# A change to a kernel

A Trainium2 kernel in raw Bass. Each change is traced through the code before it is run; then its result is given, and at the end why.

## The inputs

From the reference program:

~~~python
D_MODEL = 1024
BATCH = 1
SEQ = 512
DEPTH = 1
CHUNK = 64
BAND_PREV = 8
BAND = (BAND_PREV + 1) * CHUNK
REL_CLIP = 256
N_REL = REL_CLIP + CHUNK
W_A = D_MODEL // 2
HEAD_A = 64
H_A = W_A // HEAD_A
W_B = D_MODEL // 2
HEAD_B = 64
H_B = W_B // HEAD_B
DECAY_LORA = 64
A_LORA = 64
GATE_LORA = 128
D_FF = 4 * D_MODEL
ATT_COLS = 3 * W_A
RWKV_COLS = 3 * W_B + DECAY_LORA + A_LORA + GATE_LORA
GATE_COLS = 2 * D_MODEL
IN_COLS = ATT_COLS + RWKV_COLS + GATE_COLS
RMS_EPS = 1e-6
GN_EPS = HEAD_B * 1e-5
NEG_INF = -1e30
DEPTH_2 = 2
N_EVEN = (DEPTH_2 + 1) // 2
N_ODD = DEPTH_2 // 2
MIX_WIDTH = D_MODEL
HALF = MIX_WIDTH // 2
ML_HEADS = 4
ML_HD = HALF // ML_HEADS
ML_CHUNK = 64
FOX_HEADS = 8
FOX_HD = HALF // FOX_HEADS
FOX_QBLOCK = 128
SSM_HEADDIM = 64
SSM_HEADS = HALF // SSM_HEADDIM
SSM_GROUPS = 2
SSM_HPG = SSM_HEADS // SSM_GROUPS
SSM_STATE = 128
SSM_CONV = 4
SSM_CHUNK = 128
SSM_CONV_CH = HALF + 2 * SSM_GROUPS * SSM_STATE
POOL_WINDOWS = (2, 4, 8, 16)
FFN_CONV = 3
def setup_inputs(seed=0):
    out = dict(first_inputs(seed))
    for name, value in second_inputs(seed + 1).items():
        if name != "x":
            out[name + "_2"] = value
    return out
def setup_inputs(seed=0):
    import zlib
    import numpy as np
    out = dict(_drawn_inputs(seed))
    spreads = {}
    factors = {'ev_ml_norm_2': 8.0,
     'od_conv_b_2': 8.0,
     'od_d_skip_2': 8.0,
     'od_ssm_norm_2': 8.0,
     'od_pool_b_2': 8.0,
     'od_pool_scale_2': 2.824,
     'ffn_conv_b_2': 6.562}
    for name, (base, spread) in spreads.items():
        noise = np.random.default_rng([zlib.crc32(name.encode()), seed]).standard_normal(out[name].shape)
        drawn = base * np.exp(spread * noise) if base else spread * noise
        out[name] = __import__('jax').numpy.asarray(drawn.astype(out[name].dtype))
    for name, factor in factors.items():
        out[name] = (out[name] * factor).astype(out[name].dtype)
    return out
~~~

## The kernel

This version passes the check below. Parts that the changes do not touch are left out, as marked.

~~~python
from contextlib import ExitStack
import numpy as np
import concourse.bass as bass
from concourse import mybir
F32 = mybir.dt.float32
F32R = mybir.dt.float32r
BF16 = mybir.dt.bfloat16
I32 = mybir.dt.int32
ALU = mybir.AluOpType
ACT = mybir.ActivationFunctionType
AX_X = mybir.AxisListType.X
P = 128
T = 512
NT = T // P
D = 1024
KD = D // P
HALF = D // 2
KH = HALF // P
HEADS = 8
HD = 64
# ... lines 21 to 27 left out
RMS_EPS = 1e-6
LN_EPS = 1e-5
GN_EPS = HD * 1e-5
ALPHA = 4.0 ** 0.25
WINDOWS = (2, 4, 8, 16)
RWKV_ORDER = (12, 13, 4, 5, 6, 7, 0, 1, 2, 3, 8, 9, 10, 11)
# ... lines 34 to 38 left out
VECTORS = [("pre_mix_g", 8), ("gate_bias", 16), ("shift_mu", 14), ("w0", 4), ("a0", 4), ("k_k", 4),
# ... lines 40 to 45 left out
CONSTANTS = [("ident", 128), ("flip", 128), ("same_head", 128), ("levels", 128 * LEVELS), ("level0_t", 128),
             ("mask4", 512), ("diag_qk", 128), ("diag_st", 128), ("inv_count", 64), ("eps", 3)]
def columns(spec):
    at, out = 0, {}
# ... lines 50 to 55 left out
        self.sem, self.base = sem, 0
    def at(self, n):
        return self.base + n
    def close(self, n):
        self.base += n
class Chain:
    def __init__(self, sem):
        self.sem, self.n = sem, 0
# ... lines 64 to 67 left out
    def link(self, eng, ins):
        eng.wait_ge(self.sem, self.mark(ins))
# ... lines 70 to 73 left out
        self.block, self.loaded, self.highs, self.lows, self.used = 0, 0, 0, 0, 0
# ... lines 75 to 81 left out
    def free(self, ins, signal=None, n=0):
# ... lines 83 to 118 left out
    def close(self):
        for signal, n in self.counts:
            signal.close(n)
def network(nc, x_t, vectors, constants, rel_rev, stream, bias_line, out_t, upto=None):
    n_units = stream.shape[0]
    ctx = ExitStack()
    with ctx:
        def sb(name, shape, dt=F32):
# ... lines 127 to 148 left out
        col = sb("col", [P, 128])
        ident_h = sb("ident_h", [P, P], BF16)
        diag_qk_h = sb("diag_qk_h", [P, P], BF16)
# ... lines 152 to 154 left out
        def v(name, i=0, n=1, rows=P):
            a = vec_cols[name][0] + i
            return vec[0:rows, a:a + n]
# ... lines 158 to 160 left out
        ident = c("ident")
        eps_of = {RMS_EPS: c("eps", 0, 1), LN_EPS: c("eps", 1, 1), GN_EPS: c("eps", 2, 1)}
        one = ones[:, 0:1]
        dve_chain = Chain(sem("dve_chain"))
# ... lines 165 to 171 left out
        tile_read = Signal(sem("tile_read"))
        act_out = Signal(sem("act_out"))
        act_out2 = Signal(sem("act_out2"))
        dve_out = Signal(sem("dve_out"))
        dve_out2 = Signal(sem("dve_out2"))
        dve_out3 = Signal(sem("dve_out3"))
        high_out = Signal(sem("high_out"))
        low_out = Signal(sem("low_out"))
        pe_out = Signal(sem("pe_out"))
        pe_out2 = Signal(sem("pe_out2"))
        pe_out3 = Signal(sem("pe_out3"))
# ... lines 183 to 190 left out
        side_pe, side_act, side_dve = Signal(sem("side_pe")), Signal(sem("side_act")), Signal(sem("side_dve"))
        V, S, TE, G = nc.vector, nc.scalar, nc.tensor, nc.gpsimd
        def bank(b, a=0, n=T, rows=slice(0, P)):
            return ps[rows, b, a:a + n]
# ... lines 195 to 223 left out
        def product(pe, n_tiles, n_k, rhs, before=None, beside=None):
# ... lines 225 to 235 left out
        def weight_programs(block, act=True, before=None):
            u0 = wts.lows
            @block.sync
            def _(sp):
                wts.load(sp)
            @block.gpsimd
            def _(pool):
                if before is not None:
                    wts.subtract_low(pool, G, u0 + 1)
                    before.pool(pool)
                wts.subtract_low(pool, G)
            if act:
                @block.scalar
                def _(a):
                    wts.round_high(a, S)
# ... lines 251 to 267 left out
        def norm(src, groups, mean_of, eps, gain, out, sums, centre=False, bias=None, add_to=None, sq0=0,
# ... lines 269 to 277 left out
            with nc.Block() as block:
# ... lines 279 to 292 left out
                def _(act):
# ... lines 294 to 301 left out
                    for n, (g, t) in enumerate(order):
# ... lines 303 to 307 left out
                        if split is not None:
                            S.activation(split[:, 0, t, :], final(t), ACT.Identity,
                                         bias=0.0 if bias is None else bias(t)).then_inc(high_out.sem, 1)
# ... lines 311 to 341 left out
                    def _(pool):
                        if add_to is not None:
                            for t in range(1, KD, 2):
                                pool.wait_ge(dve_out2.sem, dve_out2.at(t + 1))
                                G.tensor_tensor(add_to(t), add_to(t), scaled(t), ALU.add).then_inc(pe_out2.sem, 1)
                        if split is not None:
                            for n in range(KD - 3):
                                wait_halves(pool, n)
                                subtract(G, n)
# ... lines 351 to 364 left out
        def wt(a):
            return lambda t: w[:, a + t, :]
# ... lines 367 to 369 left out
        def factor_pe(pe, squares, n, sums=(), dve_n=1):
# ... lines 371 to 382 left out
        def factor_act(act, n_pe, eps, centre=False, n_dve=0):
# ... lines 384 to 386 left out
            else:
                act.wait_ge(norm_pe.sem, norm_pe.at(n_pe))
                S.activation(col[:, 8:12], bank(SUMS, 4, 4), ACT.Sqrt, scale=1.0 / D,
                             bias=eps_of[eps]).then_inc(norm_act.sem, 1)
        def factor_dve(dve, n_act, centre=False):
            mean, var, r = col[:, 0:4], col[:, 4:8], col[:, 8:12]
# ... lines 393 to 527 left out
        def layer_norm(name, layer, split=True):
            def pe(p):
                factor_pe(p, (w[:, SQ_SUM, :], w[:, LAST_SQ, :]), 0, sums=(w[:, X_SUM, :], xt(KD - 1)), dve_n=2)
            def act(a):
                factor_act(a, 0, LN_EPS, centre=True, n_dve=1)
                for t in range(KD):
# ... lines 534 to 537 left out
                    S.activation(xt(t), xt(t), ACT.Identity, scale=g, bias=b).then_inc(norm_act.sem, 1)
            def dve(d):
                factor_dve(d, 1, centre=True)
                d.wait_ge(norm_pe.sem, norm_pe.at(2))
                in_pairs(d, lambda t: V.tensor_tensor(xt(t), xt(t), bank(FACTOR), ALU.mult),
                         lambda t: V.tensor_tensor(xt(t), xt(t), bank(MEAN), ALU.add).then_inc(norm_dve.sem, 1))
# ... lines 544 to 552 left out
        def to_token_major(jobs, scaled=None):
            n_banks = 4 * len(jobs)
            with nc.Block() as block:
                @block.tensor
                def _(pe):
                    for n in range(n_banks):
                        src = jobs[n // 4][0]
                        if n >= 4:
                            pe.wait_ge(tile_read.sem, tile_read.at(n - 3))
                        for t in range(4):
                            ins = TE.transpose(bank(n % 4, t * P, P), w[:, src + t, tok(0, n % 4)], ident)
                        ins.then_inc(tile_ready.sem, 1)
                @block.vector
                def _(dve):
                    for n in range(n_banks):
                        dst = jobs[n // 4][1] + n % 4
                        dve.wait_ge(tile_ready.sem, tile_ready.at(n + 1))
                        if scaled is None:
                            V.tensor_copy(w[:, dst, :], bank(n % 4)).then_inc(tile_read.sem, 1)
                        else:
                            V.tensor_tensor(w[:, dst, :].rearrange("p (h d) -> p h d", d=HD),
                                            bank(n % 4).rearrange("p (h d) -> p h d", d=HD),
                                            scaled(n % 4).unsqueeze(2).to_broadcast([P, HEADS, HD]),
                                            ALU.mult).then_inc(tile_read.sem, 1)
            tile_ready.close(n_banks)
            tile_read.close(n_banks)
# ... lines 579 to 581 left out
        def split_rows(dve, rows, n, tile, j, rest, rounded):
            left, part = w[0:n, rest, :], w[0:n, rounded, 0:256].bitcast(BF16)
            src = rows
            for k in range(3):
                dve_chain.link(dve, V.tensor_copy(part, src))
                ins = V.tensor_copy(row_parts(tile, j)[32 * k:32 * k + n], part)
                if k < 2:
                    ins = V.tensor_tensor(left, src, part, ALU.subtract)
                dve_chain.link(dve, ins)
# ... lines 591 to 610 stand in the diff
                return TE.matmul(out, w[r, q0 + t, i * P:(i + 1) * P], w[r, k0 + t, 0:(i + 1) * P],
                                 start=True, stop=stop)
            with nc.Block() as block:
                @block.tensor
                def _(pe):
# ... lines 616 to 624 stand in the diff
                            ins = TE.matmul(d, c("flip"), w[:, bias0 + hd, (3 - i) * P:T], start=False, stop=True)
                        else:
# ... lines 627 to 751 stand in the diff
                def _(sp):
                    for i in range(4):
                        sp.dma_start(x[:, 2 * i:2 * i + 2, :], x_t[2 * i * P:(2 * i + 2) * P].rearrange(
                            "(k p) t -> p k t", p=P)).then_inc(x_landed[i], 16)
                    sp.dma_start(con[:, :], constants).then_inc(con_landed, 16)
                    wts.load(sp, 1)
                    sp.dma_start(vec[:, :], vectors).then_inc(vec_landed, 16)
                    wts.load(sp, RING)
                    sp.dma_start(w[0:HEADS, 0, 0:BAND_BIAS], rel_rev).then_inc(bias_landed, 16)
                @block.vector
                def _(dve):
                    V.memset(ones[:, :], 1.0)
                    V.memset(one_head[:, :], 0.0)
                    V.memset(w[0:HEADS, 1:3, :], 0.0)
        YB, YA = 0, 4
        Q1 = 8
        def stage_qkv():
            line = w[0:HEADS, 1:3, :].rearrange("p a t -> p (a t)")
            before = first_norm()
            with nc.Block() as block:
                @block.tensor
                def _(pe):
                    product(pe, 12, KD, of(xs), before)
                @block.sync
                def _(sp):
                    sp.wait_ge(dve_out.sem, dve_out.at(1))
                    sp.dma_start(bias_line, line[:, 0:DIAG_PAD]).then_inc(dma_out.sem, 16)
                    sp.wait_ge(dma_out.sem, dma_out.at(16))
                    diagonals = bass.AP(bias_line.tensor, bias_line.offset + 1, [[1, P], [DIAG_PAD, HEADS], [1, T]])
                    sp.dma_start(w[:, 20:28, :], diagonals).then_inc(dma_out.sem, 16)
                    wts.load(sp)
                @block.gpsimd
                def _(pool):
                    wts.subtract_low(pool, G, 2)
                    before.pool(pool)
                    wts.subtract_low(pool, G)
                @block.scalar
                def _(act):
                    before.act(act)
                    for m in range(12):
                        wts.round_high(act, S, m + SPLIT)
                        act.wait_ge(tile_ready.sem, tile_ready.at(m + 1))
                        S.activation(w[:, Q1 + m, :], bank(m % 4), ACT.Copy,
                                     scale=HD ** -0.5 if m < 4 else 1.0).then_inc(tile_read.sem, 1)
                @block.vector
                def _(dve):
# ... lines 798 to 800 left out
                    V.tensor_copy(line[:, 0:REL_CLIP],
                                  w[0:HEADS, 0, 0:1].to_broadcast([HEADS, REL_CLIP])).then_inc(dve_out.sem, 1)
# ... lines 803 to 817 left out
        R, K, VV, CW, CG = 0, 8, 12, 16, 17
        LW, CM, AA, KK, GG, EE, AT, BO = 18, 22, 26, 30, 34, 38, 42, 46
        def stage_rwkv_in():
# ... lines 821 to 824 left out
            by_head = c("same_head")[:, 0::HD]
# ... lines 826 to 871 left out
            def keys(dve, t):
                kk, sq = w[:, KK + t, :], w[:, AT + t, :]
                dve_chain.link(dve, V.tensor_scalar(kk, w[:, K + t, :], v("k_k", t), None, ALU.mult))
                V.tensor_tensor(sq, kk, kk, ALU.mult).then_inc(side_dve.sem, 1)
            def rates(dve, t):
                tmp, kt = w[:, BO + t, :], w[:, K + t, :]
# ... lines 878 to 915 left out
                def _(pe):
                    product(pe, 14, KD, of(xs), beside=beside_pe)
                weight_programs(block, act=False)
                @block.scalar
                def _(act):
                    act.wait_ge(dve_out2.sem, dve_out2.at(1))
                    for n in range(14):
                        wts.round_high(act, S, u0 + n + SPLIT)
                        beside_act(act, n)
                        act.wait_ge(tile_ready.sem, tile_ready.at(n + 1))
                        if n >= 2:
                            act.wait_ge(dve_out.sem, dve_out.at(n - 1))
                        S.activation(pads[n % 2][:, 1:T + 1], bank(n % 4), ACT.Copy).then_inc(tile_read.sem, 1)
# ... lines 929 to 995 left out
        def stage_rwkv_chunks():
# ... lines 997 to 1023 left out
            def cols(ch):
# ... lines 1025 to 1029 left out
                def _(dve):
                    V.memset(w[:, N4[0]:N4[0] + 4, :], 0.0)
                    V.memset(w[:, N4[1]:N4[1] + 4, :], 0.0)
                    dve_chain.link(dve, V.memset(z, 0.0))
# ... lines 1034 to 1198 left out
        def stage_rwkv_out():
            norm(wt(YB), [[0], [1], [2], [3]], HD, GN_EPS, lambda t: v("ln_x_w", t), wt(YB), c("same_head"),
                 centre=True, bias=lambda t: v("ln_x_b", t), sq0=18)
            with nc.Block() as block:
                @block.vector
                def _(dve):
                    for t in range(4):
                        y = w[:, YB + t, :]
                        dve_chain.link(dve, V.tensor_tensor(y, y, w[:, BO + t, :], ALU.add))
                        dve_chain.link(dve, V.tensor_tensor(y, y, w[:, GG + t, :], ALU.mult))
# ... lines 1209 to 1270 left out
        def stage_linear(n_k, src, mode, out=None, sums=None, before=None):
            centre = sums == "both"
# ... lines 1273 to 1352 left out
        def stage_relu2_up(before=None):
# ... lines 1354 to 1358 left out
                def _(pe):
                    product(pe, n_tiles, KD, of(xs), before)
# ... lines 1361 to 1377 left out
                def _(dve):
                    if before is not None:
                        before.dve(dve)
                    for m in range(n_tiles):
                        r, q = w[:, RL + m % 2, :], w[:, SQ + m % 2, :]
                        dve.wait_ge(tile_read.sem, tile_read.at(m + 1))
                        V.tensor_tensor(q, r, r, ALU.mult).then_inc(dve_out.sem, 1)
                        dve.wait_ge(high_out.sem, high_out.at(m + 1))
                        dve_chain.link(dve, V.tensor_tensor(hidden1[:, 1, m, :], q,
                                                            hidden1[:, 0, m, :].bitcast(F32), ALU.subtract))
# ... lines 1388 to 1393 left out
        ROWS = 28
        ML_PARTS, FORGET_PARTS = ROWS + 4, ROWS + 5
        HM, HF2 = 0, 16
        def stage_even_in():
            scale = {0: float(P) ** -0.5, 4: HD ** -0.5}
# ... lines 1399 to 1422 left out
            def gates_act(act, m):
                if m == 6:
                    for j, n in ((1, 4), (2, 8)):
                        tmp = row(j + 3, n)
                        act.wait_ge(side_dve.sem, side_dve.at(j + 1))
                        act_chain.link(act, S.activation(tmp, tmp, ACT.Exp, scale=-1.0))
                        S.activation(tmp, tmp, ACT.Ln, bias=ones[0:n, 0:1]).then_inc(side_act.sem, 1)
            def gates_dve(dve, m):
                if m == 2:
                    dve.wait_ge(side_pe.sem, side_pe.at(1))
                    V.tensor_copy(w[0:16, GATES, :], ps[0:16, 4, :]).then_inc(side_dve.sem, 1)
                elif m == 4:
                    dve.wait_ge(side_pe.sem, side_pe.at(2))
                    for j, (_, n, b) in enumerate(rows):
                        dve_chain.link(dve, V.tensor_scalar(row(j, n), ps[0:n, 4 + j, :], v(b, rows=n), None, ALU.add))
                    for j, n in ((1, 4), (2, 8)):
                        dve_chain.link(dve, V.tensor_scalar(row(j + 3, n), row(j, n), -1.0, None, ALU.mult))
                        V.tensor_tensor(row(j + 3, n), row(j, n), row(j + 3, n), ALU.max).then_inc(side_dve.sem, 1)
                elif m in (8, 9):
                    j, n = m - 7, (4, 8)[m - 8]
                    z, tmp, out = row(j, n), row(j + 3, n), row(j + 5, n)
                    dve.wait_ge(side_act.sem, side_act.at(j))
                    dve_chain.link(dve, V.tensor_scalar(out, z, 0.0, None, ALU.min))
                    dve_chain.link(dve, V.tensor_tensor(out, out, tmp, ALU.subtract))
                    dve_chain.link(dve, V.tensor_tensor_scan(z, ones[0:n, :], out, 0.0, ALU.mult, ALU.add))
                elif m == 10:
                    V.tensor_tensor(row(0, 4), row(0, 4), row(1, 4), ALU.subtract).then_inc(side_dve.sem, 1)
                    dve_chain.link(dve, V.tensor_scalar(row(3), row(2), -1.0, None, ALU.mult))
                elif m == 11:
                    dve_chain.link(dve, V.memset(w[:, ML_PARTS:ML_PARTS + 2, :], 0.0))
                    dve.wait_ge(side_dve.sem, side_dve.at(4))
                elif m in (12, 14, 16, 18):
                    n, first, tile, j = {12: (4, ROWS + 1, ML_PARTS, 0), 14: (4, ROWS, ML_PARTS, 1),
                                         16: (8, ROWS + 2, FORGET_PARTS, 0), 18: (8, ROWS + 3, FORGET_PARTS, 1)}[m]
                    split_rows(dve, w[0:n, first, :], n, tile, j, ROWS + 6, ROWS + 7)
                elif m == 20:
                    dve.wait_ge(side_pe.sem, side_pe.at(3))
                    V.tensor_copy(col[:, 16:32], bank(7, 0, 16))
            with nc.Block() as block:
                @block.tensor
                def _(pe):
                    product(pe, 28, KD, of(xs), before, gates_pe)
                weight_programs(block, act=False, before=before)
                @block.vector
                def _(dve):
                    before.dve(dve)
                    for m in range(28):
                        dve.wait_ge(tile_ready.sem, tile_ready.at(m + 1))
                        V.tensor_scalar(w[:, m, :], bank(m % 4), v("ev_b", m), scale.get(m // 4, 1.0), ALU.add,
                                        ALU.mult).then_inc(tile_read.sem, 1)
                        gates_dve(dve, m)
                @block.scalar
                def _(act):
                    wts.round_high(act, S, u0 + SPLIT)
                    before.act(act)
# ... lines 1478 to 1501 stand in the diff
            before = layer_norm("ln1", layer)
            with nc.Block() as block:
                @block.tensor
                def _(pe):
                    product(pe, 2 * FF2, KD, of(xs), before)
                weight_programs(block, act=False, before=before)
# ... lines 1508 to 1511 left out
                def _(act):
                    def gate(j):
                        act.wait_ge(tile_read.sem, tile_read.at(2 * j + 2))
                        S.activation(w[:, y0 + 4 + j % 2, :], w[:, y0 + (2 * j + 1) % 4, :], ACT.Sigmoid
                                     ).then_inc(act_out2.sem, 1)
                        act.wait_ge(dve_out.sem, dve_out.at(j + 1))
                        S.activation(hidden2[:, 0, j, :], w[:, y0 + 2 * j % 4, :], ACT.Copy).then_inc(high_out.sem, 1)
                    wts.round_high(act, S, u0 + SPLIT)
                    before.act(act)
                    for m in range(2 * FF2):
                        wts.round_high(act, S, u0 + m + SPLIT)
                        act.wait_ge(tile_ready.sem, tile_ready.at(m + 1))
                        if m >= 4:
                            act.wait_ge(dve_out2.sem, dve_out2.at((m - 4) // 2 + 1))
                        S.activation(w[:, y0 + m % 4, :], bank(m % 4), ACT.Identity, scale=taps(m)[2],
                                     bias=v("ffn_b", layer * 44 + (m % 2) * FF2 + m // 2)).then_inc(act_out.sem, 1)
# ... lines 1528 to 1531 left out
                def _(dve):
                    def conv(m):
                        y, b = w[:, y0 + m % 4, :], bank(m % 4)
                        dve.wait_ge(act_out.sem, act_out.at(m + 1))
                        dve_chain.link(dve, V.scalar_tensor_tensor(y[:, 1:T], b[:, 0:T - 1], taps(m)[1], y[:, 1:T],
                                                                   ALU.mult, ALU.add))
                        V.scalar_tensor_tensor(y[:, 2:T], b[:, 0:T - 2], taps(m)[0], y[:, 2:T], ALU.mult,
                                               ALU.add).then_inc(tile_read.sem, 1)
                    def join(j):
                        act_gate = w[:, y0 + 4 + j % 2, :]
                        value = w[:, y0 + 2 * j % 4, :]
                        dve.wait_ge(act_out2.sem, act_out2.at(j + 1))
                        dve_chain.link(dve, V.tensor_tensor(act_gate, act_gate, w[:, y0 + (2 * j + 1) % 4, :], ALU.mult))
                        V.tensor_tensor(value, act_gate, value, ALU.mult).then_inc(dve_out.sem, 1)
                        dve.wait_ge(high_out.sem, high_out.at(j + 1))
                        V.tensor_tensor(hidden2[:, 1, j, :], value, hidden2[:, 0, j, :].bitcast(F32),
                                        ALU.subtract).then_inc(dve_out2.sem, 1)
# ... lines 1549 to 1565 left out
        def stage_odd_in():
# ... lines 1567 to 1569 left out
            dt, tmp, acs, ncs = (w[0:8, ROWS2 + i, :] for i in range(4))
# ... lines 1571 to 1610 left out
            with nc.Block() as block:
                @block.tensor
                def _(pe):
                    product(pe, 16, KD, of(xs), before, dt_pe)
                weight_programs(block, act=False, before=before)
                @block.scalar
                def _(act):
                    wts.round_high(act, S, u0 + SPLIT)
                    before.act(act)
                    for m in range(16):
# ... lines 1621 to 1625 left out
                        S.activation(w[:, m, :], bank(m % 4), ACT.Identity, scale=v("conv_w", 24 + m - 4),
                                     bias=v("conv_b", m - 4)).then_inc(act_out.sem, 1)
# ... lines 1628 to 1657 left out
        def stage_ssd():
            items = [(g, j, hh) for g in range(2) for j in range(NT) for hh in range(4)]
            n_items = len(items)
            e = [w[:, 46, :], w[:, 47, :]]
            m_ = [w[:, 48, :], w[:, 49, :]]
            with nc.Block() as block:
                @block.tensor
                def _(pe):
                    def decay(n):
                        g, j, hh = items[n]
                        a, wd = j * P, T - j * P
                        hd = 4 * g + hh
# ... lines 1670 to 1681 left out
                    def values(n):
                        g, j, hh = items[n]
                        hd = 4 * g + hh
# ... lines 1685 to 1694 left out
                def _(act):
                    for n, (g, j, hh) in enumerate(items):
                        wd = T - j * P
                        act.wait_ge(tile_ready.sem, tile_ready.at(n + 1))
                        if n >= 2:
                            act.wait_ge(dve_out.sem, dve_out.at(n - 1))
                        S.activation(e[n % 2][:, 0:wd], bank(2 + n % 2, 0, wd), ACT.Exp).then_inc(act_out.sem, 1)
                    for t in range(4):
                        S.activation(w[:, 32 + t, :], w[:, ZG + t, :], ACT.Sigmoid).then_inc(act_out2.sem, 1)
                @block.vector
                def _(dve):
                    for n, (g, j, hh) in enumerate(items):
                        wd = T - j * P
# ... lines 1708 to 1725 left out
        def stage_pool():
            with nc.Block() as block:
                @block.vector
                def _(dve):
                    for g, win in enumerate(WINDOWS):
# ... lines 1731 to 1741 left out
                        V.tensor_tensor(a, src, u, ALU.subtract).then_inc(dve_out.sem, 1)
                        dve.wait_ge(dve_out.sem, dve_out.at(g + 1))
                    for g in range(4):
                        dve.wait_ge(tile_ready.sem, tile_ready.at(g + 1))
                        dve_chain.link(dve, V.tensor_scalar(w[:, PO + g, :], bank(g), v("pool_b", g),
                                                            v("pool_scale", g), ALU.add, ALU.mult))
                @block.tensor
                def _(pe):
                    for g in range(4):
                        pe.wait_ge(dve_out.sem, dve_out.at(g + 1))
                        TE.matmul(bank(g), v("pool_w", g * P, P), w[:, PO + g, :], start=True,
                                  stop=True).then_inc(tile_ready.sem, 1)
            dve_out.close(4)
            tile_ready.close(4)
        def stage_last():
            last = layer_norm("ln2", 1, split=False)
            with nc.Block() as block:
                @block.tensor
                def _(pe):
                    last.pe(pe)
                @block.scalar
                def _(act):
                    last.act(act)
                @block.vector
                def _(dve):
                    last.dve(dve)
                @block.sync
                def _(sp):
                    for t in range(KD):
                        sp.wait_ge(norm_act.sem, norm_act.at(t + 2))
                        sp.dma_start(out_t[t * P:(t + 1) * P], x[:, t, :]).then_inc(dma_out.sem, 16)
                    sp.wait_ge(dma_out.sem, dma_out.at(16 * KD))
            last.close()
            dma_out.close(16 * KD)
        all_d = ones[:, 0:P]
        steps = [
# ... lines 1778 to 1784 stand in the diff
            ("rwkv_out", stage_rwkv_out),
            ("merge", stage_merge),
            ("w_out", lambda: stage_linear(KD, of(merged_split), "copy", wt(0), sums="squares")),
            ("up_a", lambda: stage_relu2_up(post_mix_pre_ffn())),
            ("down_a", lambda: stage_linear(FF1 // 2, of(hidden1), "copy", wt(36))),
            ("up_b", stage_relu2_up),
# ... lines 1791 to 1802 stand in the diff
            ("ffn_up_0", lambda: stage_conv_ffn_up(0)),
            ("ffn_down_0", lambda: stage_linear(FF2, of(hidden2), "residual", sums="both")),
            ("odd_in", stage_odd_in),
            ("x_tok", lambda: to_token_major([(XS, XTK)], scaled=lambda i: col[:, 16 + 8 * i:24 + 8 * i])),
            ("ssd", stage_ssd),
            ("ssm_norm", lambda: norm(wt(YS), [[0, 1, 2, 3]], HALF, LN_EPS, lambda t: v("ssm_norm", t), wt(YS),
                                      all_d, sq0=28)),
            ("pool", stage_pool),
            ("odd_out", lambda: stage_linear(KD, of(odd_split), "residual", sums="both",
                                             before=split_tiles(wt(YS), odd_split))),
            ("ffn_up_1", lambda: stage_conv_ffn_up(1)),
            ("ffn_down_1", lambda: stage_linear(FF2, of(hidden2), "residual", sums="both")),
# ... lines 1815 to 1825 left out
def weight_stream(a):
    w_in, ev, od = a["w_in"][0], a["ev_w_in_2"][0], a["od_w_in_2"][0]
    gates = blocks(w_in[:, 3328:]).reshape(2, KD, KD, P, P)
    pa, pb = (blocks(a[n][0]).reshape(KD, KH, P, P) for n in ("proj_a", "proj_b"))
    head = blocks(w_in[:, :3328]).reshape(-1, KD, P, P)
    parts = [head[:12].reshape(-1, P, P), head[[12 + m for m in RWKV_ORDER]].reshape(-1, P, P)]
# ... lines 1832 to 1844 left out
def vector_array(a):
    cols, n = columns(VECTORS)
    out = np.zeros((P, n), np.float32)
    def put(name, m, rows=P):
        at, k = cols[name]
# ... lines 1850 to 1860 left out
    put("ml_norm", tiled(a["ev_ml_norm_2"]))
# ... lines 1862 to 1882 left out
def constant_array():
    cols, n = columns(CONSTANTS)
    out = np.zeros((P, n), np.float32)
    i = np.arange(P)
    row, colm = i[:, None], i[None, :]
    def put(name, m):
        at, k = cols[name]
# ... lines 1890 to 1926 left out
~~~

## The check

Each version is built for the chip and then run in the instruction-level simulator with its race detector on. The run must end, and the outputs must be finite and agree with the reference within bounds. A version can fail by a data race, a semaphore race, a deadlock, NaN or inf, wrong values, a read of memory that it has not written, or a refusal by the build. The simulator fills memory that was never written with NaN and refuses most reads of bytes that still belong to an earlier tile. The race detector takes semaphore waits and drains, with what follows from them, as order. Queue order serves between TensorE's matmuls and transposes, except in the row-tile case below; on another engine it does not order a compute instruction's write after an earlier compute instruction's read, whatever the distance. It also counts as data races, when nothing orders them, two engines on one PSUM bank and 32-partition quadrant, reads included; two matmuls from different row tiles of one tiling mode into one bank and quadrant; and two Pool instructions in which different Q7 cores both read or both write the same 16 partitions, the cores being counted from each operand's start partition. A wait on an engine's compute instruction covers its earlier compute instructions. Most reads of SBUF or PSUM bytes last written under another tensor's name are refused, padding included.

## Change 1, to the kernel above

~~~diff
--- before.py
+++ after.py
@@ -591,20 +591,30 @@
                 src = left
         def one_hot(hd, n):
             return one_head[0:PARTS, hd:hd + 1].to_broadcast([PARTS, n])
-        def attention(kind, q0, k0, vt0, out0, tmp, parts=None, f_cols=None, bias0=None):
+        def attention(kind, q0, k0, vt0, out0, scratch, parts=None, f_cols=None, bias0=None, gate0=None):
             ml = kind == "mlstm"
             heads = ML_HEADS if ml else HEADS
             dim = HALF // heads
-            items = [(hd, i) for hd in range(heads) for i in range(NT)]
+            items = [(hd, i) for i in range(NT) for hd in range(heads)]
             n_items = len(items)
-            e = [w[:, tmp, :], w[:, tmp + 1, :]]
-            pt = [w[:, tmp + 2, :], w[:, tmp + 3, :]]
+            deep = 2 if ml else 3
+            e = [w[:, a, :] for a in scratch[0:deep]]
+            pt = [w[:, a, :] for a in scratch[deep:2 * deep]]
+            divided = [w[:, a, :] for a in scratch[2 * deep:2 * deep + 2]]
+            extra = [w[:, a, :] for a in scratch[2 * deep + 2:2 * deep + 4]]
             heads_a_tile = P // dim
             sums, negs, lows = (col[:, a:a + n_items] for a in (64, 96, 48))
-            turn_bank = (lambda n: 3) if ml else (lambda n: 2 + n % 2)
+            turn_bank = (lambda n: 2 + n % 2) if ml else (lambda n: 3 + n % 3)
+            qk_bank = lambda n: 4 + n % 2
             weighted = dve_out2 if ml else act_out
             def rows(hd):
                 return half(hd) if dim == HD else slice(0, P)
+            def value_bank(i, a=0, n=T):
+                return bank(6 + i % 2, a, n)
+            def by_head(ap):
+                return ap.rearrange("p (h d) -> p h d", d=dim)
+            def each(cols):
+                return cols.unsqueeze(2).to_broadcast([P, heads, dim])
             def query_key(n, out, stop):
                 hd, i = items[n]
                 t, r = hd // heads_a_tile, rows(hd)
@@ -616,9 +626,10 @@
                     def scores(n):
                         hd, i = items[n]
                         wd = (i + 1) * P
-                        if n >= 2:
-                            pe.wait_ge(act_out.sem, act_out.at(n - 1))
-                        d = bank(n % 2, 0, wd)
+                        b = n % deep
+                        if n >= deep:
+                            pe.wait_ge(act_out.sem, act_out.at(n - deep + 1))
+                        d = bank(b, 0, wd)
                         if not ml:
                             query_key(n, d, False)
                         if kind == "band":
@@ -627,125 +638,176 @@
                             TE.matmul(d, row_parts(parts, 0)[:, i * P:(i + 1) * P], one_hot(hd, wd),
                                       start=ml, stop=False)
                             TE.matmul(d, one_hot(hd, P), row_parts(parts, 1)[:, 0:wd], start=False, stop=False)
-                            ins = TE.matmul(bank(n % 2, i * P, P), ident_h[:, :], diag_qk_h[:, :], start=False,
+                            ins = TE.matmul(bank(b, i * P, P), ident_h[:, :], diag_qk_h[:, :], start=False,
                                             stop=True)
                         ins.then_inc(tile_ready.sem, 1)
                     def products(n):
-                        if n >= 1:
-                            pe.wait_ge(dve_out2.sem, dve_out2.at(n))
-                        query_key(n, bank(2, 0, (items[n][1] + 1) * P), True).then_inc(pe_out3.sem, 1)
+                        if n >= 2:
+                            pe.wait_ge(dve_out2.sem, dve_out2.at(n - 1))
+                        query_key(n, bank(qk_bank(n), 0, (items[n][1] + 1) * P), True).then_inc(pe_out3.sem, 1)
                     def turn(n):
                         hd, i = items[n]
                         pe.wait_ge(weighted.sem, weighted.at(n + 1))
-                        if n >= (1 if ml else 2):
-                            pe.wait_ge(act_out2.sem, act_out2.at(n if ml else n - 1))
+                        if n >= deep:
+                            pe.wait_ge(act_out2.sem, act_out2.at(n - deep + 1))
                         for j in range(i + 1):
-                            ins = TE.transpose(bank(turn_bank(n), j * P, P), e[n % 2][:, j * P:(j + 1) * P], ident)
+                            ins = TE.transpose(bank(turn_bank(n), j * P, P), e[n % deep][:, j * P:(j + 1) * P], ident)
                         ins.then_inc(pe_out.sem, 1)
                     def values(n):
                         hd, i = items[n]
                         pe.wait_ge(act_out2.sem, act_out2.at(n + 1))
+                        if hd == 0 and i >= 2:
+                            pe.wait_ge(side_dve.sem, side_dve.at(i - 1))
                         for j in range(i + 1):
-                            ins = TE.matmul(bank(4 + i, hd * dim, dim), pt[n % 2][:, j * P:(j + 1) * P],
+                            ins = TE.matmul(value_bank(i, hd * dim, dim), pt[n % deep][:, j * P:(j + 1) * P],
                                             w[:, vt0 + j, hd * dim:(hd + 1) * dim], start=(j == 0), stop=(j == i))
                         ins.then_inc(pe_out2.sem, 1)
-                    scores(0)
-                    if ml:
-                        products(0)
+                    def back(i):
+                        pe.wait_ge(dve_out3.sem, dve_out3.at(i + 1))
+                        for t in range(KH):
+                            ins = TE.transpose(value_bank(i, t * P, P), divided[i % 2][:, t * P:(t + 1) * P], ident)
+                        ins.then_inc(side_pe.sem, 1)
+                    for n in range(deep - 1):
+                        scores(n)
+                        if ml:
+                            products(n)
                     for n in range(n_items):
-                        if n + 1 < n_items:
-                            scores(n + 1)
+                        if n + deep - 1 < n_items:
+                            scores(n + deep - 1)
+                            if ml:
+                                products(n + deep - 1)
                         if n >= 1:
                             values(n - 1)
+                        done, off = divmod(n, heads)
+                        if done and off == 3:
+                            back(done - 1)
                         turn(n)
-                        if ml and n + 1 < n_items:
-                            products(n + 1)
                     values(n_items - 1)
-                    for i in range(NT):
-                        pe.wait_ge(dve_out3.sem, dve_out3.at(i + 1))
-                    for t in range(KH):
-                        for i in range(NT):
-                            ins = TE.transpose(bank(t, i * P, P), w[:, tmp + i, t * P:(t + 1) * P], ident)
-                        ins.then_inc(pe_out.sem, 1)
+                    back(NT - 1)
                 @block.vector
                 def _(dve):
                     def peak(n):
                         hd, i = items[n]
                         dve.wait_ge(tile_ready.sem, tile_ready.at(n + 1))
                         mx = col[:, n % 2:n % 2 + 1]
-                        dve_chain.link(dve, V.reduce_max(mx, bank(n % 2, 0, (i + 1) * P), AX_X))
+                        dve_chain.link(dve, V.reduce_max(mx, bank(n % deep, 0, (i + 1) * P), AX_X))
                         if ml:
                             dve_chain.link(dve, V.tensor_tensor(mx, mx, f_cols(i, hd), ALU.max))
                         V.tensor_scalar(negs[:, n:n + 1], mx, -1.0, None, ALU.mult).then_inc(dve_out.sem, 1)
                     def weight(n):
                         wd = (items[n][1] + 1) * P
-                        a = e[n % 2][:, 0:wd]
+                        a = e[n % deep][:, 0:wd]
                         dve.wait_ge(act_out.sem, act_out.at(n + 1))
                         dve.wait_ge(pe_out3.sem, pe_out3.at(n + 1))
-                        V.tensor_tensor_reduce(a, bank(2, 0, wd), a, 1.0, 0.0, ALU.mult, ALU.add,
+                        V.tensor_tensor_reduce(a, bank(qk_bank(n), 0, wd), a, 1.0, 0.0, ALU.mult, ALU.add,
                                                sums[:, n:n + 1]).then_inc(dve_out2.sem, 1)
-                    peak(0)
+                    def divide(i):
+                        own = slice(i * heads, (i + 1) * heads)
+                        s = sums[:, own]
+                        out, vals = by_head(divided[i % 2]), by_head(value_bank(i))
+                        if ml:
+                            tmp = col[:, 4:4 + heads]
+                            dve_chain.link(dve, V.tensor_scalar(tmp, s, -1.0, None, ALU.mult))
+                            dve_chain.link(dve, V.tensor_tensor(s, s, tmp, ALU.max))
+                            dve.wait_ge(side_act.sem, side_act.at(2 * i + 1))
+                            dve_chain.link(dve, V.tensor_tensor(s, s, lows[:, own], ALU.max))
+                        else:
+                            dve.wait_ge(act_out.sem, act_out.at((i + 1) * heads))
+                        dve_chain.link(dve, V.reciprocal(s, s))
+                        dve.wait_ge(pe_out2.sem, pe_out2.at((i + 1) * heads))
+                        if i >= 2:
+                            dve.wait_ge(side_pe.sem, side_pe.at(i - 1))
+                        if not ml:
+                            V.tensor_tensor(out, vals, each(s), ALU.mult).then_inc(dve_out3.sem, 1)
+                            return
+                        mean, var, r = (col[:, a:a + heads] for a in (4, 8, 12))
+                        sq = by_head(extra[0])
+                        dve_chain.link(dve, V.tensor_reduce(mean, vals, AX_X, ALU.add))
+                        dve_chain.link(dve, V.tensor_scalar(mean, mean, 1.0 / dim, None, ALU.mult))
+                        dve_chain.link(dve, V.tensor_tensor(out, vals, each(mean), ALU.subtract))
+                        dve_chain.link(dve, V.tensor_tensor(sq, out, each(s), ALU.mult))
+                        dve_chain.link(dve, V.tensor_tensor(sq, sq, sq, ALU.mult))
+                        V.tensor_reduce(var, sq, AX_X, ALU.add).then_inc(high_out.sem, 1)
+                        dve.wait_ge(side_act.sem, side_act.at(2 * i + 2))
+                        dve_chain.link(dve, V.reciprocal(r, r))
+                        dve_chain.link(dve, V.tensor_tensor(r, r, s, ALU.mult))
+                        V.tensor_tensor(out, out, each(r), ALU.mult).then_inc(dve_out3.sem, 1)
+                    def store(i):
+                        dve.wait_ge(side_pe.sem, side_pe.at(i + 1))
+                        own = slice(i * P, (i + 1) * P)
+                        if ml:
+                            for t in range(KH):
+                                ins = V.scalar_tensor_tensor(w[:, out0 + t, own], value_bank(i, t * P, P),
+                                                             v("ml_norm", t), w[:, gate0 + t, own], ALU.mult, ALU.mult)
+                        else:
+                            ins = V.tensor_copy(w[:, out0:out0 + KH, own],
+                                                value_bank(i).rearrange("p (a t) -> p a t", a=KH))
+                        ins.then_inc(side_dve.sem, 1)
+                    for n in range(deep - 1):
+                        peak(n)
                     for n in range(n_items):
-                        if n + 1 < n_items:
-                            peak(n + 1)
+                        if n + deep - 1 < n_items:
+                            peak(n + deep - 1)
                         if ml:
                             weight(n)
-                    if ml:
-                        scratch = col[:, 0:n_items]
-                        dve.wait_ge(dve_out2.sem, dve_out2.at(n_items))
-                        dve_chain.link(dve, V.tensor_scalar(scratch, sums, -1.0, None, ALU.mult))
-                        dve_chain.link(dve, V.tensor_tensor(sums, sums, scratch, ALU.max))
-                        dve.wait_ge(act_out2.sem, act_out2.at(n_items + 1))
-                        dve_chain.link(dve, V.tensor_tensor(sums, sums, lows, ALU.max))
-                    else:
-                        dve.wait_ge(act_out.sem, act_out.at(n_items))
-                    dve_chain.link(dve, V.reciprocal(sums, sums))
-                    dve.wait_ge(pe_out2.sem, pe_out2.at(n_items))
-                    for i in range(NT):
-                        V.tensor_tensor(w[:, tmp + i, :].rearrange("p (h d) -> p h d", d=dim),
-                                        bank(4 + i).rearrange("p (h d) -> p h d", d=dim),
-                                        sums[:, i::NT].unsqueeze(2).to_broadcast([P, heads, dim]),
-                                        ALU.mult).then_inc(dve_out3.sem, 1)
-                    for t in range(1, KH, 2):
-                        dve.wait_ge(pe_out.sem, pe_out.at(n_items + t + 1))
-                        V.tensor_copy(w[:, out0 + t, :], bank(t))
+                        done, off = divmod(n, heads)
+                        if done and off == 1:
+                            divide(done - 1)
+                        if done and off == 3:
+                            store(done - 1)
+                    divide(NT - 1)
+                    store(NT - 1)
                 @block.scalar
                 def _(act):
                     def exps(n):
                         wd = (items[n][1] + 1) * P
                         act.wait_ge(dve_out.sem, dve_out.at(n + 1))
-                        if n >= 2:
-                            act.wait_ge(pe_out.sem, pe_out.at(n - 1))
+                        if n >= deep:
+                            act.wait_ge(pe_out.sem, pe_out.at(n - deep + 1))
                         acc = {} if ml else {"accum_out": sums[:, n:n + 1]}
-                        S.activation(e[n % 2][:, 0:wd], bank(n % 2, 0, wd), ACT.Exp, bias=negs[:, n:n + 1],
+                        S.activation(e[n % deep][:, 0:wd], bank(n % deep, 0, wd), ACT.Exp, bias=negs[:, n:n + 1],
                                      **acc).then_inc(act_out.sem, 1)
                     def copy(n):
                         wd = (items[n][1] + 1) * P
                         act.wait_ge(pe_out.sem, pe_out.at(n + 1))
-                        if n >= 2:
-                            act.wait_ge(pe_out2.sem, pe_out2.at(n - 1))
-                        S.activation(pt[n % 2][:, 0:wd], bank(turn_bank(n), 0, wd), ACT.Copy
+                        if n >= deep:
+                            act.wait_ge(pe_out2.sem, pe_out2.at(n - deep + 1))
+                        S.activation(pt[n % deep][:, 0:wd], bank(turn_bank(n), 0, wd), ACT.Copy
                                      ).then_inc(act_out2.sem, 1)
+                    def floor(i):
+                        own = slice(i * heads, (i + 1) * heads)
+                        S.activation(lows[:, own], negs[:, own], ACT.Exp).then_inc(side_act.sem, 1)
+                    def root(i):
+                        act.wait_ge(high_out.sem, high_out.at(i + 1))
+                        S.activation(col[:, 12:12 + heads], col[:, 8:8 + heads], ACT.Sqrt, scale=1.0 / dim,
+                                     bias=eps_of[LN_EPS]).then_inc(side_act.sem, 1)
                     exps(0)
                     for n in range(n_items):
                         if n + 1 < n_items:
                             exps(n + 1)
                         copy(n)
+                        if ml:
+                            done, off = divmod(n, heads)
+                            if off == heads - 1:
+                                floor(done)
+                            if done and off == 1:
+                                root(done - 1)
                     if ml:
-                        S.activation(lows, negs, ACT.Exp).then_inc(act_out2.sem, 1)
-                    for t in range(0, KH, 2):
-                        act.wait_ge(pe_out.sem, pe_out.at(n_items + t + 1))
-                        S.activation(w[:, out0 + t, :], bank(t), ACT.Copy)
+                        root(NT - 1)
             tile_ready.close(n_items)
-            pe_out.close(n_items + KH)
+            pe_out.close(n_items)
             pe_out2.close(n_items)
             dve_out.close(n_items)
             dve_out3.close(NT)
             act_out.close(n_items)
-            act_out2.close(n_items + ml)
+            act_out2.close(n_items)
+            side_pe.close(NT)
+            side_dve.close(NT)
             if ml:
                 pe_out3.close(n_items)
                 dve_out2.close(n_items)
+                high_out.close(NT)
+                side_act.close(2 * NT)
         def stage_inputs():
             with nc.Block() as block:
                 @block.sync
@@ -1478,24 +1540,16 @@
                     for m in range(28):
                         wts.round_high(act, S, u0 + m + SPLIT)
                         gates_act(act, m)
+                        if m in (19, 20, 21, 22):
+                            act.wait_ge(tile_read.sem, tile_read.at(m - 2))
+                            o = w[:, m - 7, :]
+                            S.activation(o, o, ACT.Sigmoid)
             before.close()
             tile_ready.close(28)
             tile_read.close(28)
             side_pe.close(3)
             side_act.close(2)
             side_dve.close(4)
-        def stage_ml_gate():
-            with nc.Block() as block:
-                @block.scalar
-                def _(act):
-                    for t in range(4):
-                        S.activation(w[:, 12 + t, :], w[:, 12 + t, :], ACT.Sigmoid).then_inc(act_out.sem, 1)
-                @block.vector
-                def _(dve):
-                    for t in range(4):
-                        dve.wait_ge(act_out.sem, act_out.at(t + 1))
-                        V.tensor_tensor(w[:, HM + t, :], w[:, HM + t, :], w[:, 12 + t, :], ALU.mult)
-            act_out.close(4)
         def stage_conv_ffn_up(layer):
             y0 = 2 * FF2
             u0 = wts.block // UNIT
@@ -1778,7 +1832,7 @@
             ("inputs", stage_inputs),
             ("qkv", stage_qkv),
             ("v_tok", lambda: to_token_major([(Q1 + 8, 28)])),
-            ("band", lambda: attention("band", Q1, Q1 + 4, 28, YA, 32, bias0=20)),
+            ("band", lambda: attention("band", Q1, Q1 + 4, 28, YA, range(32, 42), bias0=20)),
             ("rwkv_in", stage_rwkv_in),
             ("rwkv_prep", stage_rwkv_prepare),
             ("rwkv_chunks", stage_rwkv_chunks),
@@ -1791,12 +1845,9 @@
             ("down_b", lambda: stage_linear(FF1 // 2, of(hidden1), "add", wt(36), sums="squares")),
             ("even_in", stage_even_in),
             ("ml_tok", lambda: to_token_major([(8, 36), (24, 40)])),
-            ("mlstm", lambda: attention("mlstm", 0, 4, 36, HM, 44, parts=ML_PARTS,
+            ("mlstm", lambda: attention("mlstm", 0, 4, 36, HM, (8, 9, 10, 11, 44, 45, 46), parts=ML_PARTS, gate0=12,
                                         f_cols=lambda i, hd: col[:, 16 + 4 * i + hd:17 + 4 * i + hd])),
-            ("ml_norm", lambda: norm(wt(HM), [[0], [1], [2], [3]], P, LN_EPS, lambda t: v("ml_norm", t), wt(HM),
-                                     all_d, centre=True, sq0=4, factor0=8)),
-            ("ml_gate", stage_ml_gate),
-            ("forget", lambda: attention("forget", 16, 20, 40, HF2, 44, parts=FORGET_PARTS)),
+            ("forget", lambda: attention("forget", 16, 20, 40, HF2, (4, 5, 6, 7, 8, 9, 10, 11), parts=FORGET_PARTS)),
             ("even_out", lambda: stage_linear(
                 KD, of(even_split), "residual", sums="both",
                 before=split_tiles(lambda t: w[:, t if t < 4 else HF2 + t - 4, :], even_split))),
~~~

### Trace

1. Hunks in order.
- Head of `attention`: items become i-major. `deep` is 2 (mlstm) or 3. Scratch tiles are split into `e`, `pt`, `divided` and `extra`. Scores use banks 0..deep-1, turns 2-3 (mlstm) or 3-5, query-key 4-5, values 6-7.
- PE: deeper `scores`/`products`, `back(i)`, and new waits on `side_dve`.
- DVE: `divide(i)` and `store(i)` move inside the item loop, with the mlstm norm and gate folded in. The old tail, with its `dve_out2` wait, is removed.
- ACT: `floor(i)` and `root(i)` on `side_act`. The closes change.
- `stage_even_in`: sigmoid of tiles 12-15 on ACT. `stage_ml_gate` goes.
- Steps: scratch `range(32, 42)` for band, `(8..11,44,45,46)` for mlstm and `(4..11)` for forget. `ml_norm` and `ml_gate` are removed.

2. Bank map. For mlstm: scores 0,1; turns 2,3; query-key 4,5; values 6,7. For the others: scores 0-2, turns 3-5, values 6,7. No roles share a bank. `scores(n)` waits `act_out.at(n - deep + 1)`, which is exps(n-deep); that exps waited for its peak, so both readers are finished. `products(n)` waits `dve_out2.at(n - 1)`, weight(n-2), the last user of bank 4+n%2. `turn(n)` waits for copy(n-deep). All close.

3. Value banks. With 4 heads, values(8) (i=2, hd=0) writes bank 6 and waits `side_dve.at(1)`, which is store(0). `back(0)` writes bank 6 after `dve_out3.at(1)`, when divide(0) has read it. Meanwhile values for i=1 go to bank 7. The start flags clear bits of a whole bank, but head groups run one after another and finished sums keep their data. Closed.

4. Could the mlstm order deadlock? DVE at n=5 runs peak(6), weight(5), divide(0). The divide needs floor(0) (ACT n=3), `pe_out2.at(4)` (values(3), PE n=4) and root(0) (ACT n=5, after exps(6) and copy(5)). exps(6) needs peak(6), already issued; copy(5) needs turn(5), which needs weight(5), also issued. PE n=7 runs back(0), needing divide(0) from DVE n=5; DVE n=7 runs store(0), needing back(0). At the tail, ACT ends with root(3), DVE divide(3) raises `high_out` to 4, PE `back(3)` follows, then store(3). No cycle.

5. The same with depth 3 and 8 heads. DVE n=9 has issued peak(11) before divide(0), which needs values(7) from PE n=8. PE n=11 does scores(13), needing exps(10), then values(10), then back(0). DVE n=11 issued peak(13) and waits for back(0). exps(m) waits `pe_out.at(m - 2)`, turn(m-3). The last divide waits `act_out.at(32)`. No cycle.

6. `side_act` counts: floor(0) at n=3 gives 1, root(0) at 5 gives 2, floor(1) at 7 gives 3, and so on to root(3), 8. The waits `2*i+1` and `2*i+2` match, one engine raises them, and `close(2 * NT)` is 8. `high_out` gets 4, `dve_out3` 4, `side_pe` 4, `side_dve` 4. Closed.

7. Does `store` overwrite queries still in use? HM=0 equals q0=0, and HF2=16 equals the forget q0. store(i) writes only columns of block i. query_key for block i reads those columns, and all those products precede divide(i) through `pe_out2`. Keys (4-7, 20-23) are untouched. mlstm scratch 8-11 held the values, already transposed to 36-39. Forget scratch 4-11 is dead after mlstm; `extra` is empty there and unused. Band scratch 32-41 misses 8-15, 20-31 and output 4-7. Closed on printed lines.

8. Sigmoid in `even_in`: m=19 waits `tile_read.at(17)` and touches tile 12, whose write gives tile_read 13; m=22 waits 20 for tile 15. The new readers of these tiles are in a later block. Closed.

9. Small columns. mean 4-7, var 8-11, r 12-15, `f_cols` 16-31, lows 48-63, sums 64-79, negs 96-111: disjoint. root(i) rewrites r after `high_out.at(i + 1)`, a later DVE instruction than divide(i-1)'s last read of r, so it is covered. `divided[i % 2]` waits for back(i-2). `mx` reuse is covered by the link in the intervening peak. Norm arithmetic: squares of `(vals-mean)*s`, then r multiplied by s, equals the old normalisation.

10. Same-engine reads on DVE: is `sums` visible to divide? `weight(n)` writes `sums[:, n:n + 1]` with `.then_inc(dve_out2.sem, 1)` and no DVE wait. divide(i) begins `dve_chain.link(dve, V.tensor_scalar(tmp, s, -1.0, None, ALU.mult))` and reads sums 4i..4i+3. For i=0, weight(3) is followed by peak(4+1) at n=4, whose link waits on a later DVE instruction and covers it. For i=1 and i=2, peak(9) and peak(13) do the same.

11. The last trip, i=3. At n=15 `if n + deep - 1 < n_items` is 16 < 16, false, so there is no peak. weight(15) writes sums[:, 15]. Then off is 3, so store(2) runs: it waits `side_pe.at(3)` and issues four `scalar_tensor_tensor` without a link. The loop ends and divide(3) reads sums[:, 12:16] at once.

12. Does `side_pe.at(3)` imply weight(15)? back(2) runs at PE n=15 after values(14) and before `turn(n)`. The PE wait for `dve_out2.at(16)` is in turn(15), after back(2). The most recent weight implied is weight(14), from turn(14). The `side_act.at(7)` wait in divide(3) comes only after the two instructions that use s. The removed tail had `dve.wait_ge(dve_out2.sem, dve_out2.at(n_items))` for exactly this read.

13. Does queue order help? The Trainium skill's VectorE page says the DRAIN does not make a same-engine read-after-write safe, although it measured one intervening op as removing the stale value. Here four store instructions intervene, so the value may well be right in practice. The check, however, takes waits and drains as order and credits queue order expressly only to TensorE. The write of sums[:, 15] and its read, then its overwrite in `V.tensor_tensor(s, s, tmp, ALU.max)`, are tied only by queue position; the first link covers the overwrite, but not the first read.

14. Non-mlstm: sums come from ACT, and `act_out.at((i + 1) * heads)` is waited for before the reciprocal. No hole there.

15. Weighing. Banks, counts, tile reuse and cycles close. One access stays unordered on every schedule: divide(3)'s first read of sums[:, 15] in mlstm after weight(15). The forecast is a data race on SBUF in the mlstm step. The remaining doubt is whether the detector credits a DVE read several instructions after its write.

Verdict before the run: it fails with a data race (chance of passing: 17 in 100).

### Result

The version failed with a data race.

~~~text
RaceCondition: Single-core race (core 0)
READ(col) without proper synchronization with prior op WRITE(col) which is DVE instruction #857, but this READ is only synchronized with DVE instructions through #856.
Prior Instruction I-9952 : DVE TENSOR_TENSOR_REDUCE wait:S[pe_out3]>=16 out=[dt.float32@work_set+4608:[[25600, 128], [1, 512]], dt.float32@col_set+79:[[128, 128], [1, 1]]] in=[dt.float32@ps_set+2560:[[4096, 128], [1, 512]], dt.float32@work_set+4608:[[25600, 128], [1, 512]], 0, 1] isa_opcode=174 verify=True op_name=TENSOR_TENSOR_REDUCE rd1_en=True subdim=0 shape=CustomDveShape.TTSS imm2=0.0 row=1 perf_max=0 stateful=False 
Current Instruction I-9958 : DVE TensorScalarPtr out=[dt.float32@col_set+4:[[128, 128], [1, 4]]] in=[dt.float32@col_set+76:[[128, 128], [1, 4]], -1] op0=AluOpType.mult reverse0=False op1=AluOpType.bypass reverse1=False apply_transpose=False is_tensor_scalar_addr=False is_scalar_tensor_tensor=False is_tensor_tensor_scan=False negate_second_output=False  update:S[dve_chain]++1
~~~

## Trying a fix

Steps 10 to 12 found this: the prior WRITE, DVE instruction #857, is `weight(15)` at `col_set+79`, `sums[:, 15]`. The current READ of `col_set+76`, four columns, is the first `tensor_scalar` of `divide(3)`, synchronized only through #856. It needs the `dve_out2` wait that the removed tail had.

~~~diff
--- before.py
+++ after.py
@@ -708,4 +708,5 @@
                         if ml:
                             tmp = col[:, 4:4 + heads]
+                            dve.wait_ge(dve_out2.sem, dve_out2.at((i + 1) * heads))
                             dve_chain.link(dve, V.tensor_scalar(tmp, s, -1.0, None, ALU.mult))
                             dve_chain.link(dve, V.tensor_tensor(s, s, tmp, ALU.max))
~~~

For i=3 the wait asks for 16, the increment that `weight(15)` itself raises, so the read is ordered. Each `weight` it counts is issued earlier on the same engine, so no cycle arises: those weights need no later DVE work. Counts and `dve_out2.close(n_items)` stay as they are. The remaining risk is a later fault in the tail or in the forget step that this race hid; the bank and tile recount finds none. Chance of passing: 88 in 100.

The patched version passed the check.

The run confirms that the added wait cures the race and that no other fault shows behind it; the patched version was not run on a chip. For i = 0, 1 and 2 the wait adds no order, since a linked `peak` already covers those weights, so it acts only in `divide(3)`. No overlap between engines and no part of the change is given up. The printed code shows no second place to mend: the other kinds wait on `act_out`.

## Why change 1 failed

The rule that decides the case is the check's: it takes semaphore waits and drains, with what follows from them, as order, so a Vector read needs a wait or a drain that covers the earlier Vector write. Before the change, one wait for all `n_items` weights stood ahead of the first read of `sums`.

The Trainium skill's VectorE page says DRAIN alone does not make this safe, yet it measured one intervening op removing the stale read. Four intervene here, so likely only the checker objects; this pair was not run on a chip.

The trace in hindsight. The forecast of a data race was right. Steps 11 and 12 decided it, and both hold: the last trip has no `peak`, and `side_pe.at(3)` implies only `weight(14)`.

The result settles the doubt left in step 15: the detector does not credit a Vector read placed several instructions after its write. The counts of steps 4, 6, 10 and 12 recount correctly. The patched version differs only by the added wait, and its pass agrees with the no-deadlock, bank and tile-reuse findings as far as the simulator goes.

To carry over. When a final batch computation is moved into a pipelined loop, check the last trip separately: a guarded prefetch that carried the same-engine completion wait may no longer be issued, so the reader then needs another wait or drain that covers the producer, such as a wait on the producer's semaphore.
